# A change to a kernel

A Trainium2 kernel in Tile. Each change is traced through the code before it is run; then its result is given, and at the end why.

## The inputs

From the reference program:

~~~python
D_MODEL = 1024
BATCH = 1
SEQ = 1024
DEPTH = 1
MEM_LEN = 256
HEAD_DIM = 64
NSA_HEADS = 8
NSA_GROUPS = 2
NSA_HPG = NSA_HEADS // NSA_GROUPS
NSA_WIDTH = NSA_HEADS * HEAD_DIM
KV_WIDTH = NSA_GROUPS * HEAD_DIM
CMP_BLOCK = 32
CMP_STRIDE = 16
CMP_HIDDEN = 256
SLC_BLOCK = 64
SLC_TOPK = 16
WINDOW = 512
NSA_Q_BLOCK = 64
FORCE = 1e6
CONV_WIDTH = 512
CONV_KSIZE = 31
MEM_HEADS = 4
MEM_HEAD_DIM = 128
MEM_WIDTH = MEM_HEADS * MEM_HEAD_DIM
N_BRANCH = 3
D_FF = -(-8 * D_MODEL // (3 * 256)) * 256
IN_COLS = NSA_WIDTH + 6 * KV_WIDTH + 3 * NSA_HEADS + 2 * CONV_WIDTH + MEM_WIDTH + N_BRANCH * D_MODEL
RMS_EPS = 1e-6
LN_EPS = 1e-5
kernel_name = "nsa_conformer_memxattn_gated_hybrid"
_drawn_inputs = setup_inputs
def setup_inputs(seed: int = 0) -> dict:
    key = jax.random.key(seed)
    k = jax.random.split(key, 24)
    f32 = jnp.float32
    L = DEPTH
    def nrm(kk, shape, fan_in):
        return jax.random.normal(kk, shape, f32) * (fan_in ** -0.5)
    def gain(kk, shape):
        return 1.0 + 0.02 * jax.random.normal(kk, shape, f32)
    def small(kk, shape):
        return 0.01 * jax.random.normal(kk, shape, f32)
    return {
        "x": jax.random.normal(k[0], (BATCH, SEQ, D_MODEL), f32),
        "mem": jax.random.normal(k[1], (BATCH, MEM_LEN, D_MODEL), f32),
        "norm_mix": gain(k[2], (L, D_MODEL)),
        "w_in": nrm(k[3], (L, D_MODEL, IN_COLS), D_MODEL),
        "nsa_qk_norm": gain(k[4], (L, 4, HEAD_DIM)),
        "cmp_pos": 2.0 * small(k[5], (L, 2, CMP_BLOCK, HEAD_DIM)),
        "cmp_w1": nrm(k[6], (L, 2, CMP_BLOCK * HEAD_DIM, CMP_HIDDEN), CMP_BLOCK * HEAD_DIM),
        "cmp_w2": nrm(k[7], (L, 2, CMP_HIDDEN, HEAD_DIM), CMP_HIDDEN),
        "w_nsa_out": nrm(k[8], (L, NSA_WIDTH, D_MODEL), NSA_WIDTH),
        "conv_w": nrm(k[9], (L, CONV_KSIZE, 1, CONV_WIDTH), CONV_KSIZE),
        "conv_b": small(k[10], (L, CONV_WIDTH)),
        "conv_ln_g": gain(k[11], (L, CONV_WIDTH)),
        "conv_ln_b": small(k[12], (L, CONV_WIDTH)),
        "w_conv_out": nrm(k[13], (L, CONV_WIDTH, D_MODEL), CONV_WIDTH),
        "norm_mem": gain(k[14], (L, D_MODEL)),
        "w_mem_kv": nrm(k[15], (L, D_MODEL, 2 * MEM_WIDTH), D_MODEL),
        "mem_qk_norm": gain(k[16], (L, 2, MEM_HEAD_DIM)),
        "w_mem_out": nrm(k[17], (L, MEM_WIDTH, D_MODEL), MEM_WIDTH),
        "w_out": nrm(k[18], (L, D_MODEL, D_MODEL), D_MODEL),
        "norm_ffn": gain(k[19], (L, D_MODEL)),
        "w_gate": nrm(k[20], (L, D_MODEL, D_FF), D_MODEL),
        "w_up": nrm(k[21], (L, D_MODEL, D_FF), D_MODEL),
        "w_down": nrm(k[22], (L, D_FF, D_MODEL), D_FF),
    }
def setup_inputs(seed=0):
    import zlib
    import numpy as np
    out = dict(_drawn_inputs(seed))
    spreads = {}
    factors = {'norm_mix': 6.408,
     'nsa_qk_norm': 8.0,
     'cmp_pos': 31.723,
     'conv_b': 39.999,
     'conv_ln_g': 32.906,
     'conv_ln_b': 182.206,
     'norm_mem': 8.0,
     'mem_qk_norm': 8.0,
     'norm_ffn': 14.336}
    for name, (base, spread) in spreads.items():
        noise = np.random.default_rng([zlib.crc32(name.encode()), seed]).standard_normal(out[name].shape)
        drawn = base * np.exp(spread * noise) if base else spread * noise
        out[name] = __import__('jax').numpy.asarray(drawn.astype(out[name].dtype))
    for name, factor in factors.items():
        out[name] = (out[name] * factor).astype(out[name].dtype)
    return out
~~~

## The kernel

This version passes the check below. Parts that the changes do not touch are left out, as marked.

~~~python
from contextlib import ExitStack
import concourse.bass as bass
import concourse.tile as tile
from concourse import mybir
from concourse.masks import make_identity
from concourse._compat import with_exitstack
F32 = mybir.dt.float32
F32R = mybir.dt.float32r
BF16 = mybir.dt.bfloat16
AF = mybir.ActivationFunctionType
OP = mybir.AluOpType
AX = mybir.AxisListType
PSUM = bass.MemoryType.PSUM
DRAM = bass.MemoryType.DRAM
P = 128
S = 1024
D = 1024
NT = S // P
KT = D // P
FF = 2816
MEM = 256
NEG = -1.0e30
BIG = 3.0e38
RMS_EPS = 1e-6
LN_EPS = 1e-5
C_Q, C_KC, C_VC, C_KV, C_G, C_A, C_AG, C_QM, C_GM = 0, 512, 640, 768, 1280, 1304, 1816, 2328, 2840
TAPS = 31
FILL, TAP = 2000000, 1000000
ORDER = mybir.DependencyInfo(mybir.DependencyClass.NoSync, mybir.DependencyReason.DATA)
N_EARLY = 12
WB, LAG, SPREAD = 6, 4, 97
TAP_LEAD = 12
N_MAIN, N_W, N_F = 16, 3, 2
# ... lines 34 to 38 left out
):
    nc = tc.nc
    x, mem, out = x[0], mem[0], out[0]
    w_in, w_mem_kv, w_out = w_in[0], w_mem_kv[0], w_out[0]
    w_gate, w_up, w_down = w_gate[0], w_up[0], w_down[0]
    cp = ctx.enter_context(tc.tile_pool(name="consts", bufs=1))
    slabs = ctx.enter_context(tc.tile_pool(name="slabs", bufs=N_MAIN))
    wsp = ctx.enter_context(tc.tile_pool(name="wsp", bufs=N_W))
    wfp = ctx.enter_context(tc.tile_pool(name="wfp", bufs=N_F))
    stage = ctx.enter_context(tc.tile_pool(name="stage", bufs=2))
    t4p = ctx.enter_context(tc.tile_pool(name="t4p", bufs=4))
    t2p = ctx.enter_context(tc.tile_pool(name="t2p", bufs=6))
    fstp = ctx.enter_context(tc.tile_pool(name="fstp", bufs=1))
    fzp = ctx.enter_context(tc.tile_pool(name="fzp", bufs=2))
    smp = ctx.enter_context(tc.tile_pool(name="smp", bufs=12))
    cnt = [3, 3, 1]
    psp = [ctx.enter_context(tc.tile_pool(name=f"psp{i}", bufs=c, space=PSUM)) for i, c in enumerate(cnt)]
    pfp = ctx.enter_context(tc.tile_pool(name="pfp", bufs=8 - sum(cnt), space=PSUM))
    drp = ctx.enter_context(tc.tile_pool(name="drp", bufs=1, space=DRAM))
    count = [0]
    def nm(s):
        count[0] += 1
        return f"{s}_{count[0]}"
    def slab(shape, dt=F32R):
        return slabs.tile([P] + shape, dt, tag="slab", name=nm("slab"))
    def wslab(shape, dt=F32R):
        return wsp.tile([P] + shape, dt, tag="wsl", name=nm("wsl"))
    def fslab(shape, dt=F32R):
        return wfp.tile([P] + shape, dt, tag="fsl", name=nm("fsl"))
    turn = [0, 0, 0]
    def anyslab(shape, dt=F32R):
        turn[0] += 1
        return (fslab if turn[0] % 5 in (2, 4) else wslab)(shape, dt)
    def t4(shape, dt=F32):
        return t4p.tile([P] + shape, dt, tag="t4", name=nm("t4"))
    def t2(shape, dt=F32, p=P):
        return t2p.tile([p] + shape, dt, tag="t2", name=nm("t2"))
    def small(n):
        if n > 8:
            return smp.tile([P, n], F32, tag="smw", name=nm("smw"), bufs=3)
        return smp.tile([P, n], F32, tag="sm", name=nm("sm"))
    order = [i for j in range(max(cnt)) for i, c in enumerate(cnt) if j < c]
    def bank(shape, dt=F32, p=P, at=None):
        if at is None:
            turn[1] += 1
            at = order[turn[1] % len(order)]
        return psp[at].tile([p] + shape, dt, tag=f"ps{at}", name=nm("ps"))
    def fbank(shape, dt=F32, p=P):
        return pfp.tile([p] + shape, dt, tag="pf", name=nm("pf"))
    def anybank(shape, dt=F32, p=P):
        turn[2] += 1
        j = turn[2] % 8
        return fbank(shape, dt, p) if j == 7 else bank(shape, dt, p, order[j])
    def const(shape, dt, name, p=P):
        return cp.tile([p] + shape, dt, tag=name, name=name)
    class low:
        def __init__(self, by):
            self.by = by
        def __enter__(self):
            self.was = tc.cur_priority
            tc.cur_priority = self.was + self.by
        def __exit__(self, *a):
            tc.cur_priority = self.was
    def sub(eng, o, a, b):
        eng.tensor_tensor(o, a, b, op=OP.subtract)
    def split(hi, lo, src, eng=None):
        m = nc.scalar.copy(hi, src)
        return m, (eng or nc.vector).tensor_tensor(lo, src, hi.bitcast(F32), op=OP.subtract)
    roots = []
    def recip_rms(ss, n, eps, w):
        r = small(w)
        roots.append(nc.scalar.activation(r, ss, AF.Sqrt, scale=1.0 / n, bias=eps).ins)
        q = small(w)
        nc.vector.reciprocal(q, r)
        return q
    products = []
    def mm(o, a, b, start, stop):
        m = nc.tensor.matmul(o, a, b, start=start, stop=stop)
        n = 1
        for d in o.shape[1:]:
            n *= d
        products.append((m.ins, n if a.dtype == F32R else 4 * n))
        return m
    def mm3(o, ah, al, bh, bl, start, stop):
        first = mm(o, ah, bh, start, False)
        mm(o, ah, bl, False, False)
        mm(o, al, bh, False, stop)
        return first
    warm = small(1)
    nc.vector.memset(warm, 1.0)
    nc.scalar.activation(warm, warm, AF.Sqrt)
    ident = const([P], F32, "ident")
    make_identity(nc, ident)
    identr = const([P], F32R, "identr")
    nc.vector.tensor_copy(identr, ident)
    ones = const([P], F32, "ones")
    nc.vector.memset(ones, 1.0 / 512)
    strip = const([768], BF16, "strip")
    nc.gpsimd.memset(strip, 0.0)
    nc.gpsimd.affine_select(strip[:, :P], strip[:, :P], pattern=[[1, P]], base=0, channel_multiplier=-1,
                            compare_op=OP.is_gt, fill=NEG)
    nc.gpsimd.affine_select(strip[:, 640:], strip[:, 640:], pattern=[[-1, P]], base=0, channel_multiplier=1,
                            compare_op=OP.is_ge, fill=NEG)
    cmask = const([NT, 64], BF16, "cmask")
    nc.gpsimd.memset(cmask, 0.0)
    nc.gpsimd.affine_select(cmask, cmask, pattern=[[P, NT], [-16, 64]], base=-31, channel_multiplier=1,
                            compare_op=OP.is_ge, fill=NEG)
    rowok = const([1], F32, "rowok")
    nc.gpsimd.memset(rowok, 1.0)
    nc.gpsimd.affine_select(rowok, rowok, pattern=[[0, 1]], base=-31, channel_multiplier=1,
                            compare_op=OP.is_ge, fill=0.0)
    gn = const([4, 64], F32, "gn")
    gm = const([2, P], F32, "gm")
    cw = const([4, TAPS + 3], F32, "cw")
    pos = const([2, 16], F32, "pos")
    w2s = const([2, 2, 64], F32, "w2s")
    gsb = const([NT, 24], F32, "gsb")
    rqm = const([NT, 4], F32, "rqm")
    rqn = const([NT, 8], F32, "rqn")
    kcmp = const([P], F32R, "kcmp")
    vcmp = const([2, P], F32R, "vcmp")
    zd = drp.tile([3, KT, P, S], F32, tag="zd", name="zd")
    ud = drp.tile([4, P, S], F32, tag="ud", name="ud")
    od = drp.tile([4, P, S], F32, tag="od", name="od")
    md = drp.tile([4, P, S], F32, tag="md", name="md")
    qraw = drp.tile([2, NT, P, 512], F32, tag="qraw", name="qraw")
    gcol = const([2 * KT], F32, "gcol")
    def follow(m, i, why):
        tc.add_manual_dep(m.ins, i.name, ORDER, reason=why)
    his = []
    def norm_row(v, after=None):
        ss = small(1)
        m = nc.scalar.activation(t2([D], BF16), v, AF.Square, accum_out=ss)
        if after is not None:
            follow(m, after, "squares between casts")
        r = recip_rms(ss, D, RMS_EPS, 1)
        nc.vector.tensor_scalar(v, v, r, None, op0=OP.mult)
    def turn_pair(src, g0, dests, after=None):
        for kp in range(4):
            b = turned_pair([src[:, tt, :] for tt in range(2)], kp, after)
            hi, lo = dests(kp)
            for kk in range(2):
                g = gcol[:, g0 + 2 * kp + kk:g0 + 2 * kp + kk + 1]
                his.append(nc.scalar.activation(hi[:, kk], b[:, kk], AF.Copy, scale=g).ins)
                nc.vector.scalar_tensor_tensor(lo[:, kk], b[:, kk], g, hi[:, kk].bitcast(F32), op0=OP.mult,
                                               op1=OP.subtract)
    def turned_pair(js, kp, after=None):
        b = bank([2, 256])
        for kk in range(2):
            k = 2 * kp + kk
            for tt in range(2):
                m = nc.tensor.transpose(b[:, kk, tt * P:(tt + 1) * P], js[tt][:, k * P:(k + 1) * P], ident)
                if after is not None:
                    follow(m, after, "tiles by turns with products")
        return b
    XN = [[None] * 4 for _ in range(2)]
    def xn(hl, k, half, a=0, b=512):
        return XN[half][k // 2][:, hl, k % 2, a:b]
    def rows2(src, r0):
        xs = slab([2, D], F32)
        for tt in range(2):
            nc.sync.dma_start(xs[:, tt, :], src[r0 + tt * P:r0 + (tt + 1) * P, :])
        return xs
    def rows_x(tp):
        for tt in range(2):
            norm_row(xin[tp][:, tt, :], his[-1] if tp else None)
    def turn_x(tp):
        half, q = tp // 2, tp % 2
        if q == 0:
            for kp in range(4):
                XN[half][kp] = slab([2, 2, 512])
        turn_pair(xin[tp], 0, lambda kp: tuple(XN[half][kp][:, hl, :, q * 256:(q + 1) * 256] for hl in range(2)),
                  products[-1][0] if tp else None)
    def unit(src, shape, alloc=wslab, eng=None, load=False):
        if alloc is fslab:
            st = fstp.tile([P] + shape, F32, tag="fst", name=nm("fst"))
        else:
            st = stage.tile([P] + shape, F32, tag="st", name=nm("st"))
        ld = nc.sync.dma_start(st, src)
        w = alloc([2] + shape)
        split(w[:, 0], w[:, 1], st, eng)
        return (w, ld.ins) if load else w
    def col_unit(w, c0, n=P, alloc=wslab, eng=None, load=False):
        return unit(w[:, c0:c0 + n].rearrange("(k p) c -> p k c", p=P), [w.shape[0] // P, n], alloc, eng,
                    load)
    def row_units(w, c0, alloc=wslab, eng=None):
        return [unit(w[u * 512:(u + 1) * 512, c0:c0 + 256].rearrange("(k p) c -> p k c", p=P), [4, 256], alloc, eng)
                for u in range(2)]
    def chan_proj(w, half, act=xn, n=P, alloc=bank):
        o = alloc([512])
        for k in range(KT):
            mm3(o[:n], w[:, 0, k, :], w[:, 1, k, :], act(0, k, half), act(1, k, half), k == 0, k == KT - 1)
        return o
    def tok_proj(ws, tp, act=xn, alloc=bank, between=None):
        o = alloc([2, 256])
        for tt in range(2):
            if tt == 1 and between is not None:
                between()
            t = 2 * tp + tt
            half, a = t // 4, (t % 4) * P
            for k in range(KT):
                w = ws[k // 4]
                mm3(o[:, tt, :], act(0, k, half, a, a + P), act(1, k, half, a, a + P), w[:, 0, k % 4, :],
                    w[:, 1, k % 4, :], k == 0, k == KT - 1)
        return o
    def wide_unit(w, c0, u, alloc=wslab):
        st = stage.tile([P, 2, 512], F32, tag="st", name=nm("st"))
        nc.sync.dma_start(st, wide_rows(w, c0, u))
        if alloc is t4:
            w_ = (t4([2, 512], F32R), t4([2, 512], F32R))
        else:
            w_ = alloc([2, 2, 512])
            w_ = (w_[:, 0], w_[:, 1])
        split(w_[0], w_[1], st)
        return w_
    def wide_rows(w, c0, u):
        return w[u * 256:(u + 1) * 256, c0:c0 + 512].rearrange("(k p) c -> p k c", p=P)
# ... lines 256 to 269 left out
    def queries(ws, t, j, stat):
        h = stat.shape[2]
        ps = wide_proj(ws, t)
        raw, sq = t2([512]), t2([h, 512 // h])
        m = nc.scalar.copy(raw, ps)
        if j == 0:
            follow(m, roots[-1], "behind the next rows' roots")
        nc.sync.dma_start(qraw[j, t], raw)
        nc.scalar.activation(sq, ps.rearrange("p (h d) -> p h d", h=h), AF.Square)
        nc.vector.tensor_reduce(stat[:, t, :], sq, axis=AX.X, op=OP.add)
    def stat_rms(stat):
        nc.scalar.activation(stat, stat, AF.Sqrt, scale=stat.shape[2] / 512.0, bias=RMS_EPS)
        nc.vector.reciprocal(stat, stat)
    def heads_norm(v, qn):
        a, h, d = v.shape[1:]
        sq = t2([a, h, d])
        nc.scalar.activation(sq, v, AF.Square)
        ss = small(a * h)
        nc.vector.tensor_reduce(ss, sq.rearrange("p a h d -> p (a h) d"), axis=AX.X, op=OP.add)
        r = recip_rms(ss, d, RMS_EPS, a * h)
        rb = r.rearrange("p (a h) -> p a h", a=a)[:, :, :, None].to_broadcast([P, a, h, d])
        nc.vector.tensor_tensor(qn, v, rb, op=OP.mult)
    def gain_mul(t, g):
        a, h, d = t.shape[1:]
        nc.vector.tensor_tensor(t, t, g[:, None, None, :].to_broadcast([P, a, h, d]), op=OP.mult)
# ... lines 295 to 343 left out
    def tap(ct, s):
        u, acc = U[ct][:, 0], U[ct][:, 1]
        if s == 0:
            return nc.vector.tensor_scalar(acc, u, cw[:, ct, 30:31], cw[:, ct, 31:32], op0=OP.mult, op1=OP.add)
        return nc.vector.scalar_tensor_tensor(acc[:, s:], u[:, :S - s], cw[:, ct, 30 - s:31 - s], acc[:, s:],
                                              op0=OP.mult, op1=OP.add)
# ... lines 350 to 362 left out
    st = stage.tile([P, KT, 24], F32, tag="st", name=nm("st"))
# ... lines 364 to 368 left out
    for half in range(2):
# ... lines 370 to 376 left out
        nc.scalar.activation(gT[:24, c], gT[:24, c], AF.Sigmoid)
    b = bank([NT, 24])
    for t in range(NT):
        nc.tensor.transpose(b[:, t, :], gT[:24, t * P:(t + 1) * P], ident[:24, :24])
    nc.vector.tensor_copy(gsb, b)
    def compress_in(kind, c0):
        w = col_unit(w_in, c0)
        raw = t4([2, 512])
        for half in range(2):
            ps = chan_proj(w, half)
            for g in range(2):
                for par in range(2):
                    o = raw[par * 64:(par + 1) * 64, g, half * 256:(half + 1) * 256]
                    i = ps[g * 64:(g + 1) * 64, par::2]
                    nc.scalar.copy(o, i)
        rv = raw.rearrange("p g (i m) -> p m g i", m=8)
        AB = slab([2, 8, 2, 64], F32)
        A, B = AB[:, 0], AB[:, 1]
        nc.vector.tensor_tensor(A, rv, pos[:, kind, 0:8, None, None].to_broadcast([P, 8, 2, 64]), op=OP.add)
        nc.gpsimd.memset(B[:, :, :, 63:64], 0.0)
        for g in range(2):
            nc.vector.tensor_tensor(B[:, :, g, 0:63], rv[:, :, g, 1:64],
                                    pos[:, kind, 8:16, None].to_broadcast([P, 8, 63]), op=OP.add)
        return A, B
    def compress(kind, A, B):
        ph = [bank([P]) for _ in range(2)]
        for q in range(2):
            w1 = wslab([8, 256], F32)
            nc.sync.dma_start(w1, cmp_w1[0, kind, q * 1024:(q + 1) * 1024, :].rearrange("(m p) j -> p m j", p=P))
            src = B if q else A
            for m in range(8):
                for j in range(2):
                    mm(ph[j], w1[:, m, j * P:(j + 1) * P], src[:, m], q == 0 and m == 0, q == 1 and m == 7)
        hT = t2([2, P])
        for j in range(2):
            nc.scalar.activation(hT[:, j, :], ph[j], AF.Gelu_apprx_tanh)
        return hT
    def compress_out(kind, hT, after=None):
        o = bank([64])
        for j in range(2):
            m = mm(o, hT[:, j, :], w2s[:, kind, j, :], j == 0, j == 1)
            if after is not None:
                follow(m, after, "second layer behind products")
        if kind == 0:
            jk, ss = t2([64]), small(1)
            nc.scalar.activation(jk, o, AF.Square, accum_out=ss)
            r = recip_rms(ss, 64, RMS_EPS, 1)
            kn = t2([64])
            nc.vector.scalar_tensor_tensor(kn, o, r, gn[:, 1, :], op0=OP.mult, op1=OP.mult)
            cat = t2([2, 64], F32R)
            split(cat[:, 0], cat[:, 1], kn)
            return cat
        vr = t2([2, 64], p=64)
        for g in range(2):
            nc.scalar.copy(vr[:, g, :], o[g * 64:(g + 1) * 64, :])
        split(vcmp[:64, :, 0:64], vcmp[:64, :, 64:128], vr)
        nc.scalar.copy(vcmp[64:], vcmp[:64].bitcast(F32))
    def turn_keys(cat, after):
        b = bank([P], F32R)
        follow(nc.tensor.transpose(b, cat.rearrange("p a d -> p (a d)"), identr), after, "turned behind products")
        nc.vector.tensor_copy(kcmp, b.bitcast(F32))
    kin = compress_in(0, C_KC)
    vin = compress_in(1, C_VC)
    hk = compress(0, *kin)
    xs = rows2(mem, 0)
    for tt in range(2):
        norm_row(xs[:, tt, :])
    hv = compress(1, *vin)
    cat = compress_out(0, hk, products[-1][0])
    MN = [slab([2, 4, 256]) for _ in range(2)]
    turn_pair(xs, KT, lambda kp: tuple(MN[kp // 2][:, hl, 2 * (kp % 2):2 * (kp % 2) + 2, :] for hl in range(2)))
    def mn(hl, k, half, a, b):
        return MN[k // 4][:, hl, k % 4, a:b]
    KM = slab([2, 4, 256])
    VM = slab([2, 2, 512])
    for hp in range(2):
        ps = tok_proj(row_units(w_mem_kv, hp * 256), 0, mn).rearrange("p t (h d) -> p t h d", h=2)
        if hp == 0:
            turn_keys(cat, products[-1][0])
            compress_out(1, hv, products[-1][0])
        kn = t2([2, 2, P])
        heads_norm(ps, kn)
        gain_mul(kn, gm[:, 1, :])
        b = bank([2, 256])
        for h in range(2):
            for tt in range(2):
                nc.tensor.transpose(b[:, h, tt * P:(tt + 1) * P], kn[:, tt, h, :], ident)
        split(KM[:, 0, 2 * hp:2 * hp + 2, :], KM[:, 1, 2 * hp:2 * hp + 2, :], b)
    for hp in range(2):
        ps = tok_proj(row_units(w_mem_kv, 512 + hp * 256), 0, mn)
        split(VM[:, 0, :, hp * 256:(hp + 1) * 256], VM[:, 1, :, hp * 256:(hp + 1) * 256], ps)
    msc = float(P) ** -0.5
    def mem_qT(hp, tp):
        qn = t2([2, 2, P])
        nc.sync.dma_start(qn.rearrange("p t h d -> p t (h d)"),
                          qraw[0, 2 * tp:2 * tp + 2, :, hp * 256:(hp + 1) * 256].rearrange("t p c -> p t c"))
        nc.vector.tensor_tensor(qn, qn, rqm[:, 2 * tp:2 * tp + 2, 2 * hp:2 * hp + 2, None].to_broadcast([P, 2, 2, P]),
                                op=OP.mult)
        gain_mul(qn, gm[:, 0, :])
        b = bank([2, 256])
        for h in range(2):
            for tt in range(2):
                nc.tensor.transpose(b[:, h, tt * P:(tt + 1) * P], qn[:, tt, h, :], ident)
        QM = t4([2, 2, 256], F32R)
        split(QM[:, 0], QM[:, 1], b)
        return QM
    def mem_softmax(hp, tp, QM):
        pm = t4([2, 2, 256])
        mx, nb, den, rec = small(4), small(4), small(4), small(4)
        bs = []
        for tt in range(2):
            b = bank([2, 256])
# ... lines 489 to 500 left out
        for tt in range(2):
            for h in range(2):
                j = 2 * tt + h
                nc.gpsimd.tensor_scalar(pm[:, tt, h, :], pm[:, tt, h, :], rec[:, j:j + 1], 1.0,
                                        op0=OP.mult, op1=OP.mult)
        return pm
    def mem_out(hp, tp, pm, after=None):
        pts = []
        for mb in range(2):
            b = bank([2, 256])
            for h in range(2):
                for tt in range(2):
                    m = nc.tensor.transpose(b[:, h, tt * P:(tt + 1) * P], pm[:, tt, h, mb * P:(mb + 1) * P], ident)
                    if after is not None:
                        follow(m, after, "last tiles behind the next products")
            ph, pl = t2([2, 256], F32R), t2([2, 256], F32R)
            split(ph, pl, b)
            pts.append((ph, pl))
        o = bank([2, 256])
        for h in range(2):
            hh = 2 * hp + h
            for mb in range(2):
                ph, pl = pts[mb]
                mm3(o[:, h, :], VM[:, 0, mb, hh * P:(hh + 1) * P], VM[:, 1, mb, hh * P:(hh + 1) * P],
                    ph[:, h, :], pl[:, h, :], mb == 0, mb == 1)
        om = t2([2, 256])
        nc.vector.tensor_copy(om, o)
        nc.sync.dma_start(md[2 * hp:2 * hp + 2, :, tp * 256:(tp + 1) * 256].rearrange("h p t -> p h t"), om)
    def mem_attention(hp, ws):
        QM, pm = {0: mem_qT(hp, 0)}, {}
        for tp in range(5):
            if tp < 3:
                QM[tp + 1] = mem_qT(hp, tp + 1)
            if tp < 4:
                pm[tp] = mem_softmax(hp, tp, QM[tp])
                queries(ws, 4 * hp + tp, 1, rqn)
            if 0 < tp < 4 or tp == 4 and hp == 0:
                mem_out(hp, tp - 1, pm[tp - 1])
        return pm[3]
    ws = [wide_unit(w_in, C_Q, u, alloc=slab if u == 3 else wslab) for u in range(4)]
    mem_attention(0, ws)
    pm3 = mem_attention(1, ws)
    stat_rms(rqn)
    KSW = [slab([2, S]) for _ in range(2)]
    VSW = [slab([NT, 2, P]) for _ in range(2)]
    ws = [wide_unit(w_in, C_KV, u, alloc=t4 if u == 3 else wslab) for u in range(4)]
    def keys(t, cat):
        b = bank([2, 2, P], F32R)
        for j in range(4):
            nc.tensor.transpose(b[:, j // 2, j % 2, :], cat[:, j].rearrange("p a d -> p (a d)"), identr)
        for s in range(2):
            nc.vector.tensor_copy(KSW[s][:, :, t * P:(t + 1) * P], b[:, s].bitcast(F32))
    last = None
    for t in range(NT):
        v = wide_proj(ws, t).rearrange("p (s a g d) -> p s a g d", s=2, a=2, g=2)
        if t == 0:
            mem_out(1, 3, pm3, products[-1][0])
        kn = t2([2, 2, 64])
        heads_norm(v[:, :, 0], kn)
        nc.vector.tensor_tensor(kn, kn, gn[:, 2:4, None, :].to_broadcast([P, 2, 2, 64]), op=OP.mult)
        cat = t2([4, 2, 64], F32R)
        split(cat[:, :, 0, :], cat[:, :, 1, :], kn.rearrange("p s g d -> p (s g) d"))
        for s in range(2):
            split(VSW[s][:, t, :, 0:64], VSW[s][:, t, :, 64:128], v[:, s, 1])
        if last is not None:
            keys(t - 1, last)
        last = cat
    keys(NT - 1, last)
    with low(TAP):
        along = products[first_tap:]
        total, run, j = sum(n for _, n in along), 0, 0
        for m, n in along:
            while j < len(taps) and run * (len(taps) + TAP_LEAD) >= j * total:
                tc.add_manual_dep(tap(*taps[j]).ins, m.name, ORDER, reason="taps along the projections")
# ... lines 575 to 578 left out
    def balanced(n):
        return [n] if n <= 4 else [n - n // 2, n // 2]
    def softmax_tail(i, g, br, h0, den, tiles):
        n = len(tiles)
        rec = small(n)
        nc.vector.reciprocal(rec, den)
        if br == 0 and i == 0:
            nc.vector.tensor_scalar(rec, rec, rowok, None, op0=OP.mult)
        for h in range(n):
            c0 = (4 * g + h0 + h) * 3 + br
            nc.gpsimd.tensor_scalar(tiles[h], tiles[h], rec[:, h:h + 1], gsb[:, i, c0:c0 + 1], op0=OP.mult, op1=OP.mult)
    QS, OB, QN, anchors = {}, {}, {}, []
    def load_q(i):
        QN[i] = t2([8, 64])
        nc.sync.dma_start(QN[i].rearrange("p h d -> p (h d)"), qraw[1, i])
        nc.vector.tensor_tensor(QN[i], QN[i], rqn[:, i, :, None].to_broadcast([P, 8, 64]), op=OP.mult)
    def scores(u):
        i, g, br, hp = u
        if br == 0:
            if g == 0 and i + 1 < NT:
                load_q(i + 1)
            qd = t2([4, 2, 64])
            nc.gpsimd.tensor_tensor(qd, QN[i][:, 4 * g:4 * g + 4, None, :].to_broadcast([P, 4, 2, 64]),
                                    gn[:, 0, None, None, :].to_broadcast([P, 4, 2, 64]), op=OP.mult)
            b = bank([4, P], at=1)
            for h in range(4):
                nc.tensor.transpose(b[:, h, :], qd[:, h].rearrange("p a d -> p (a d)"), ident)
            QT = stage.tile([P, 2, 4, P], F32R, tag="st", name=nm("qt"))
            split(QT[:, 0], QT[:, 1], b)
            QS[(i, g)] = QT
        QT = QS[(i, g)]
        if br == 0:
            mn_, den = small(4), small(4)
            b = bank([4, 64], at=0)
            for h in range(4):
                mm(b[:, h, :], QT[:, 0, h, :], kcmp[:, g * 64:(g + 1) * 64], True, False)
                mm(b[:, h, :], QT[:, 1, h, :], kcmp[:, g * 64:(g + 1) * 64], False, True)
            pc = t2([4, 64])
            tiles = [pc[:, h, :] for h in range(4)]
            for h in range(4):
                nc.vector.tensor_tensor_reduce(tiles[h], b[:, h, :], cmask[:, i, :], op0=OP.add, op1=OP.min,
                                               scale=-0.125, scalar=BIG, accum_out=mn_[:, h:h + 1])
                nc.scalar.activation(tiles[h], tiles[h], AF.Exp, scale=-1.0, bias=mn_[:, h:h + 1],
                                     accum_out=den[:, h:h + 1])
            softmax_tail(i, g, br, 0, den, tiles)
            return tiles
        K = KSW[br - 1]
        k0 = 0 if br == 1 else max(0, i - 4)
        nb = i + 1 - k0
        turn[0] += 1
        pt = (wslab if turn[0] % 5 < 3 else slab)([2, S], F32)
        tiles = [pt[:, h, :nb * P] for h in range(2)]
        mn_, den = small(4), small(2)
        ch = balanced(nb)
        for h in range(2):
            kb, last = k0, None
            for ci, n in enumerate(ch):
                b = bank([512], at=0)[:, :n * P]
                mm(b, QT[:, 0, 2 * hp + h, :], K[:, g, kb * P:(kb + n) * P], True, False)
                mm(b, QT[:, 1, 2 * hp + h, :], K[:, g, kb * P:(kb + n) * P], False, True)
                if ci == len(ch) - 1:
                    m = strip[:, 768 - n * P:]
                elif br == 2:
                    m = strip[:, :n * P]
                else:
                    m = strip[:, P:(n + 1) * P]
                acc = mn_[:, 2 * h + ci:2 * h + ci + 1]
                o = (kb - k0) * P
                nc.vector.tensor_tensor_reduce(tiles[h][:, o:o + n * P], b, m, op0=OP.add, op1=OP.min,
                                               scale=-0.125, scalar=BIG if last is None else last, accum_out=acc)
                last = acc
                kb += n
            nc.scalar.activation(tiles[h], tiles[h], AF.Exp, scale=-1.0, bias=last, accum_out=den[:, h:h + 1])
        softmax_tail(i, g, br, 2 * hp, den, tiles)
        return tiles
    def values(u, tiles):
        i, g, br, hp = u
        if br == 0:
            OB[0] = bank([4, P], at=2)
        o = OB[0]
        if br == 0:
            b = bank([4, P], at=1)
            for h in range(4):
                nc.tensor.transpose(b[:64, h, :], tiles[h], ident)
            pt = t2([4, P], F32R)
            split(pt[:64], pt[64:], b[:64])
            m = mm(o.rearrange("p h q -> p (h q)"), vcmp[:, g, :], pt.rearrange("p h q -> p (h q)"), True, False)
            anchors.append((3, m.ins))
            return
        V = VSW[br - 1]
        k0 = 0 if br == 1 else max(0, i - 4)
        nb = i + 1 - k0
        oh = o[:, 2 * hp:2 * hp + 2, :].rearrange("p h q -> p (h q)")
        for j0 in range(0, nb, 2):
            js = range(j0, min(j0 + 2, nb))
            b = bank([2, 2, P], at=1)
            pt = t4([2, 2, 2 * P], F32R)
            for j in js:
                for h in range(2):
                    nc.tensor.transpose(b[:, j - j0, h, :], tiles[h][:, j * P:(j + 1) * P], ident)
            n = len(js)
            bv = b.rearrange("p j h q -> p j (h q)")
            split(pt[:, 0, :n], pt[:, 1, :n], bv[:, :n])
            for j in js:
                for hl in range(2):
                    m = mm(oh, V[:, k0 + j, g, :], pt[:, hl, j - j0, :], False,
                           br == 2 and hp == 1 and j == nb - 1 and hl == 1)
        anchors.append((WB + nb, m.ins))
        if br == 2 and hp == 1:
            bot = t2([2, 2, P], p=64)
            nc.scalar.copy(bot, o[64:128].rearrange("p (a b) q -> p a b q", b=2))
            oT = t2([2, P])
            for par in range(2):
                nc.vector.tensor_tensor(oT[par * 64:(par + 1) * 64],
                                        o[0:64].rearrange("p (a b) q -> p a b q", b=2)[:, :, par, :],
                                        bot[:, :, par, :], op=OP.add)
            nc.sync.dma_start(od[2 * g:2 * g + 2, :, i * P:(i + 1) * P].rearrange("h p t -> p h t"), oT)
    units = []
    for i in range(NT):
        for g in range(2):
            units += [(i, g, 0, 0), (i, g, 1, 0), (i, g, 1, 1), (i, g, 2, 0), (i, g, 2, 1)]
    load_q(0)
    ahead = []
    for u in units:
        if len(ahead) >= LAG:
            values(*ahead.pop(0))
        ahead.append((u, scores(u)))
    for u_ in ahead:
        values(*u_)
    late = (3 * KT - N_EARLY) * 2 * KT
    total = sum(w_ for w_, _ in anchors)
    spread, run = [], 0
    for w_, ins in anchors:
        run += w_
        while len(spread) < min(late, late * run * 100 // (total * SPREAD)):
            spread.append(ins)
    with low(FILL):
        for n_ in range(3 * KT):
            b_, d_ = n_ // KT, n_ % KT
            w = col_unit(w_in, C_GM + b_ * D + d_ * P, alloc=fslab,
                         eng=nc.vector if n_ < N_EARLY else nc.gpsimd)
            for h_ in range(2):
                ps = fbank([512])
                for k in range(KT):
                    first = mm3(ps, w[:, 0, k, :], w[:, 1, k, :], xn(0, k, h_), xn(1, k, h_), k == 0, k == KT - 1)
                    j = ((n_ - N_EARLY) * 2 + h_) * KT + k
                    if j >= 0:
                        tc.add_manual_dep(first.ins, spread[j].name, ORDER, reason="spread over the attention")
                z = fzp.tile([P, 512], F32, tag="fz", name=nm("fz"))
                nc.scalar.copy(z, ps)
                nc.sync.dma_start(zd[b_, d_, :, h_ * 512:(h_ + 1) * 512], z)
    def layer_norm(units):
        U = [slab([2, S], F32) for _ in range(4)]
        for ct in range(4):
            nc.sync.dma_start(U[ct][:, 1], ud[ct])
        def sum4(part):
            for a, b_ in ((0, 1), (2, 3), (0, 2)):
                i0 = U[a][:, part] if (a, b_) != (0, 2) else U[0][:, 0]
                i1 = U[b_][:, part] if (a, b_) != (0, 2) else U[2][:, 0]
                nc.vector.tensor_tensor(U[a][:, 0], i0, i1, op=OP.add)
                yield
        halves = [slice(half * 512, (half + 1) * 512) for half in range(2)]
        yield from sum4(1)
        for c in halves:
            pm_ = anybank([512])
            mm(pm_, ones, U[0][:, 0, c], True, True)
            for ct in range(4):
                nc.vector.tensor_tensor(U[ct][:, 1, c], U[ct][:, 1, c], pm_, op=OP.subtract)
# ... lines 747 to 751 left out
        for c in halves:
            pv = anybank([512])
            mm(pv, ones, U[0][:, 0, c], True, True)
            rs = t2([512])
            nc.scalar.activation(rs, pv, AF.Sqrt, scale=1.0, bias=LN_EPS)
# ... lines 757 to 768 left out
    acc = [slab([2, S], F32) for _ in range(4)]
    MG = [[None] * 4 for _ in range(2)]
# ... lines 771 to 773 left out
    for n_, (br, wt) in enumerate(branches):
        ins = nxt
        for dp in range(4):
# ... lines 777 to 781 left out
            for d_ in (2 * dp, 2 * dp + 1):
# ... lines 783 to 788 left out
                for half in range(2):
# ... lines 790 to 802 left out
                    if n_ == 2:
# ... lines 804 to 806 left out
                        split(m[:, 0, d_ % 2, :], m[:, 1, d_ % 2, :], a)
    def mg(hl, k, half, a, b):
        return MG[half][k // 2][:, hl, k % 2, a:b]
    hd = drp.tile([4, P, 2, D], F32, tag="hd", name="hd")
    FH = FF // P // 2
    ad = drp.tile([FF // P, P, S], F32, tag="ad", name="ad")
    ads = drp.tile([4, FH, P, 512], F32, tag="ads", name="ads")
    def emit_act(f, half, a):
        nc.sync.dma_start(ad[f][:, half * 512:(half + 1) * 512], a)
    def left_low(f, a0, a1):
        s_ = t2([512])
        sub(nc.gpsimd, s_, a0, a1)
        nc.sync.dma_start(ads[2, f], s_)
    def left_high(f, a0, a1):
        k = f - FH
        s_ = slab([4, 512], F32)
        nc.sync.dma_start(s_[:, 0], ad[k][:, 512:])
        nc.sync.dma_start(s_[:, 1], ad[k][:, :512])
        nc.gpsimd.tensor_tensor(s_[:, 0], a1, s_[:, 0], op=OP.add)
        sub(nc.gpsimd, s_[:, 1], s_[:, 0], s_[:, 1])
        sub(nc.gpsimd, s_[:, 2], a0, s_[:, 1])
        nc.sync.dma_start(ads[0, k], s_[:, 0])
        nc.sync.dma_start(ads[1, k], s_[:, 1])
        nc.sync.dma_start(ads[3, k], s_[:, 2])
    def gate_up(f):
        return [col_unit(w, f * P, alloc=anyslab) for w in (w_gate, w_up)]
    def plain(f, half, w):
        pg = chan_proj(w[0], half, alloc=anybank)
        s_ = t2([512])
        nc.scalar.activation(s_, pg, AF.Silu)
        pu = chan_proj(w[1], half, alloc=anybank)
        nc.vector.tensor_tensor(s_, pu, s_, op=OP.mult)
        emit_act(f, half, s_)
        return s_
    T = [[None] * 2 for _ in range(4)]
    raw, held, last = [None, None], [[], []], []
    def sb_fz():
        return fzp.tile([P, 2, 256], F32, tag="fz", name=nm("fz"))
    js = [[None] * 2 for _ in range(4)]
    def scale_h(t):
        ss = small(1)
        nc.vector.tensor_tensor(ss, sq2[t][:, 0:1], sq2[t][:, 1:2], op=OP.add)
        r = recip_rms(ss, D, RMS_EPS, 1)
        js[t // 2][t % 2] = t4([D])
        nc.vector.scalar_tensor_tensor(js[t // 2][t % 2], H[t // 2][:, t % 2, :], r, gff, op0=OP.mult, op1=OP.mult)
    def norm_h(tp):
# ... lines 853 to 857 left out
        at = []
        def turned(kp):
            b = turned_pair(js[tp], kp)
            at.append(split(XN[half][kp][:, 0, :, c], XN[half][kp][:, 1, :, c], b))
            return b
        def keep(n, j, v, c=c):
            if T[n][j] is None:
                T[n][j] = slab([2, 2, 512])
            two = split(T[n][j][:, 0, :, c], T[n][j][:, 1, :, c], v)
            if last:
                for pair_ in last:
                    for m, behind in zip(two, pair_):
                        tc.add_manual_dep(m.ins, behind.ins.name, ORDER, reason="sums' parts behind the rows'")
# ... lines 871 to 897 left out
    H = [None] * 4
    gff = fstp.tile([P, D], F32, tag="fst", name="gff")
    nc.sync.dma_start(gff, norm_ffn.to_broadcast([P, D]))
    sq2 = [small(2) for _ in range(NT)]
    def out_units(c):
        return [unit(w_out[u * 256:(u + 1) * 256, c * 512:(c + 1) * 512].rearrange("(k p) c -> p k c", p=P), [2, 512],
                     alloc=anyslab) for u in range(4)]
# ... lines 905 to 938 left out
    def pieces(f):
        st = []
        for w in (w_gate, w_up):
            r = stage.tile([P, 2, 4, P], F32, tag="st", name=nm("st"))
# ... lines 943 to 951 left out
        if f % 2 == 0:
            A, S12, S34 = (wslab([2, 2, 4, P]) for _ in range(3))
            U = fstp.tile([P, 2, 4, P], F32R, tag="fst", name=nm("u2"))
            U = (U[:, 0], U[:, 1])
        else:
            A, S12, S34 = (al([2, 2, 4, P]) for al in (fslab, fslab, slab))
            U = tuple(fzp.tile([P, 4, P], F32R, tag="fz", name=nm("u2")) for _ in range(2))
# ... lines 959 to 963 left out
    def product(w, o):
        ps = anybank([512])
        for k in range(4):
            mm3(ps, w(0, k), w(1, k), o(0, k), o(1, k), k == 0, k == 3)
        return ps
    def seven(f, A, S12, S34, U):
        def wt(t, n_):
            return lambda hl, k: t[:, hl, n_, k, :]
        def xb(half, u):
            return lambda hl, k: xn(hl, 4 * u + k, half)
        def ts(n_):
            return lambda hl, k: T[n_][k // 2][:, hl, k % 2, :]
        def plus(o, a_, b_):
            nc.vector.tensor_tensor(o, a_, b_, op=OP.add)
# ... lines 978 to 999 left out
    cols = [slice(0, 512), slice(512, 1024)]
    chain = [slab([2, 2, 512], F32) for _ in range((FH + 1) // 2)]
    pools = ([0, 0, 0, 2], [1, 1, 1, None])
    X, Y = [[fbank([512]) if i is None else bank([512], at=i) for i in at] for at in pools]
    H = [slab([2, D], F32) for _ in range(4)]
    def ch(k):
        return chain[k // 2][:, k % 2]
    def src2():
        turn[0] += 1
        if turn[0] % 3:
            return t4([2, 512])
        return stage.tile([P, 2, 512], F32, tag="st", name=nm("st"))
    def wq(k, kh, dh):
        f = kh * FH + k
        return w_down[f * P:(f + 1) * P, cols[dh]]
    def aq(k, th, kh):
        return ad[kh * FH + k][:, cols[th]]
    def pair(dst, left, right):
        nc.sync.dma_start(dst[:, 0], left)
        nc.sync.dma_start(dst[:, 1], right)
        return dst
    def one(src):
        r = t2([512])
        nc.sync.dma_start(r, src)
        return r
    def p1(k):
        if k in (3, 5, 7, 9):
            tp = (k - 3) // 2
            nc.sync.dma_start(H[tp], hd[tp])
        return pair(src2(), aq(k, 0, 0), wq(k, 0, 0))
    def p5(k):
        c = pair(ch(k), ads[0, k], wq(k, 0, 1))
        sub(nc.vector, c[:, 1], c[:, 1], one(wq(k, 0, 0)))
        return c
    def p6(k):
        c = ch(k)
        nc.sync.dma_start(c[:, 0], ads[1, k])
        sub(nc.vector, c[:, 1], one(wq(k, 1, 1)), c[:, 1])
        return c
    def p3(k):
        return pair(src2(), ads[3, k], wq(k, 1, 1))
    def p7(k):
        c = pair(src2(), ads[2, k], wq(k, 1, 1))
        sub(nc.vector, c[:, 1], c[:, 1], one(wq(k, 0, 1)))
        return c
    def p2(k):
        return pair(src2(), aq(k, 0, 1), wq(k, 1, 0))
    def p4(k):
        c = pair(src2(), aq(k, 1, 1), wq(k, 1, 0))
        sub(nc.vector, c[:, 1], c[:, 1], ch(k)[:, 1])
        return c
    def product(B, srcs, start, last=False):
        def operand(k):
            s_ = srcs(k)
            o = anyslab([2, 2, 512])
            split(o[:, 0], o[:, 1], s_)
            return o
        def run(k, t, o):
            r = slice(t * P, (t + 1) * P)
            ah, al, bh, bl = o[:, 0, 0, r], o[:, 1, 0, r], o[:, 0, 1], o[:, 1, 1]
            for j, (a_, b_) in enumerate(((ah, bh), (ah, bl), (al, bh))):
                nc.tensor.matmul(B[t], a_, b_, start=start and k == 0 and j == 0, stop=k == FH - 1 and j == 2,
                                 skip_group_check=True)
# ... lines 1063 to 1072 left out
    def into(B, th, dh, final):
        for t in range(4):
            tp = 2 * (t // 2) + th
            h = H[tp][:, t % 2, cols[dh]]
            nc.vector.tensor_tensor(h, B[t], h, op=OP.add)
            if final:
                r0 = tp * 256 + t % 2 * P
                nc.sync.dma_start(out[r0:r0 + P, cols[dh]], h)
# ... lines 1081 to 1094 left out
_INS = ["x", "mem", "norm_mix", "w_in", "nsa_qk_norm", "cmp_pos", "cmp_w1", "cmp_w2", "w_nsa_out", "conv_w", "conv_b",
        "conv_ln_g", "conv_ln_b", "w_conv_out", "norm_mem", "w_mem_kv", "mem_qk_norm", "w_mem_out", "w_out",
        "norm_ffn", "w_gate", "w_up", "w_down"]
_OUTS = [((1, 1024, 1024), "float32")]
def kernel(**inputs):
# ... lines 1100 to 1106 left out
    for name in _INS:
        a = _np.ascontiguousarray(inputs[name])
        arrays[f"in_{name}_dram"] = a
        args.append(nc.dram_tensor(f"in_{name}_dram", a.shape, _mybir.dt.from_np(a.dtype), kind="ExternalInput").ap())
    for i, (shape, dtype) in enumerate(_OUTS):
        dt = _mybir.dt.from_np(_np.dtype(dtype))
        args.append(nc.dram_tensor(f"out_{i}_dram", shape, dt, kind="ExternalOutput").ap())
# ... lines 1114 to 1118 left out
~~~

## The check

Each version is built for the chip and then run in the instruction-level simulator with its race detector on. The run must end, and the outputs must be finite and agree with the reference within bounds. A version can fail by a data race, a semaphore race, a deadlock, NaN or inf, wrong values, a read of memory that it has not written, or a refusal by the build. The simulator fills memory that was never written with NaN and refuses most reads of bytes that still belong to an earlier tile. Tile gives a tile its slot at its first write; tiles of one tag take their slots in the order in which the code first writes them, while other ready work may be reordered; a deadlock over slots is found when the kernel is built.

## Change 1, to the kernel above

~~~diff
--- before.py
+++ after.py
@@ -51,7 +51,7 @@
     fstp = ctx.enter_context(tc.tile_pool(name="fstp", bufs=1))
     fzp = ctx.enter_context(tc.tile_pool(name="fzp", bufs=2))
     smp = ctx.enter_context(tc.tile_pool(name="smp", bufs=12))
-    cnt = [3, 3, 1]
+    cnt = [3, 2, 2]
     psp = [ctx.enter_context(tc.tile_pool(name=f"psp{i}", bufs=c, space=PSUM)) for i, c in enumerate(cnt)]
     pfp = ctx.enter_context(tc.tile_pool(name="pfp", bufs=8 - sum(cnt), space=PSUM))
     drp = ctx.enter_context(tc.tile_pool(name="drp", bufs=1, space=DRAM))
@@ -155,7 +155,7 @@
     gsb = const([NT, 24], F32, "gsb")
     rqm = const([NT, 4], F32, "rqm")
     rqn = const([NT, 8], F32, "rqn")
-    kcmp = const([P], F32R, "kcmp")
+    kcmp = const([2, 64], F32R, "kcmp")
     vcmp = const([2, P], F32R, "vcmp")
     zd = drp.tile([3, KT, P, S], F32, tag="zd", name="zd")
     ud = drp.tile([4, P, S], F32, tag="ud", name="ud")
@@ -423,8 +423,9 @@
             r = recip_rms(ss, 64, RMS_EPS, 1)
             kn = t2([64])
             nc.vector.scalar_tensor_tensor(kn, o, r, gn[:, 1, :], op0=OP.mult, op1=OP.mult)
-            cat = t2([2, 64], F32R)
-            split(cat[:, 0], cat[:, 1], kn)
+            cat = t2([2, 2, 64], F32R)
+            split(cat[:, 0, 0], cat[:, 1, 0], kn)
+            nc.vector.tensor_copy(cat[:, :, 1], cat[:, :, 0].bitcast(F32))
             return cat
         vr = t2([2, 64], p=64)
         for g in range(2):
@@ -432,9 +433,13 @@
         split(vcmp[:64, :, 0:64], vcmp[:64, :, 64:128], vr)
         nc.scalar.copy(vcmp[64:], vcmp[:64].bitcast(F32))
     def turn_keys(cat, after):
-        b = bank([P], F32R)
-        follow(nc.tensor.transpose(b, cat.rearrange("p a d -> p (a d)"), identr), after, "turned behind products")
-        nc.vector.tensor_copy(kcmp, b.bitcast(F32))
+        b = bank([2, P], F32R)
+        for hl in range(2):
+            follow(nc.tensor.transpose(b[:, hl], cat[:, hl].rearrange("p a d -> p (a d)"), identr), after,
+                   "turned behind products")
+        for g in range(2):
+            r = slice(g * 64, g * 64 + 64)
+            nc.vector.tensor_copy(kcmp[r], b[r, :, r].bitcast(F32))
     kin = compress_in(0, C_KC)
     vin = compress_in(1, C_VC)
     hk = compress(0, *kin)
@@ -547,7 +552,7 @@
     def keys(t, cat):
         b = bank([2, 2, P], F32R)
         for j in range(4):
-            nc.tensor.transpose(b[:, j // 2, j % 2, :], cat[:, j].rearrange("p a d -> p (a d)"), identr)
+            nc.tensor.transpose(b[:, j // 2, j % 2, :], cat[:, j // 2, j % 2].rearrange("p g d -> p (g d)"), identr)
         for s in range(2):
             nc.vector.tensor_copy(KSW[s][:, :, t * P:(t + 1) * P], b[:, s].bitcast(F32))
     last = None
@@ -558,8 +563,8 @@
         kn = t2([2, 2, 64])
         heads_norm(v[:, :, 0], kn)
         nc.vector.tensor_tensor(kn, kn, gn[:, 2:4, None, :].to_broadcast([P, 2, 2, 64]), op=OP.mult)
-        cat = t2([4, 2, 64], F32R)
-        split(cat[:, :, 0, :], cat[:, :, 1, :], kn.rearrange("p s g d -> p (s g) d"))
+        cat = t2([2, 2, 2, 64], F32R)
+        split(cat[:, :, 0], cat[:, :, 1], kn)
         for s in range(2):
             split(VSW[s][:, t, :, 0:64], VSW[s][:, t, :, 64:128], v[:, s, 1])
         if last is not None:
@@ -592,70 +597,84 @@
         QN[i] = t2([8, 64])
         nc.sync.dma_start(QN[i].rearrange("p h d -> p (h d)"), qraw[1, i])
         nc.vector.tensor_tensor(QN[i], QN[i], rqn[:, i, :, None].to_broadcast([P, 8, 64]), op=OP.mult)
-    def scores(u):
-        i, g, br, hp = u
+    def pair_scores(banks, QT, h, cols):
+        for j, (ql, kl) in enumerate(((0, 0), (0, 1), (1, 0))):
+            for g in range(2):
+                r = slice(g * 64, g * 64 + 64)
+                m = nc.tensor.matmul(banks[g], QT[r, ql, h, :], cols[kl][r], start=j == 0, stop=j == 2,
+                                     tile_position=(g * 64, 0))
+                products.append((m.ins, 0))
+    def scores(i, br, hp):
         if br == 0:
-            if g == 0 and i + 1 < NT:
+            if i + 1 < NT:
                 load_q(i + 1)
             qd = t2([4, 2, 64])
-            nc.gpsimd.tensor_tensor(qd, QN[i][:, 4 * g:4 * g + 4, None, :].to_broadcast([P, 4, 2, 64]),
+            nc.gpsimd.tensor_tensor(qd, QN[i].rearrange("p (g h) d -> p h g d", g=2),
                                     gn[:, 0, None, None, :].to_broadcast([P, 4, 2, 64]), op=OP.mult)
             b = bank([4, P], at=1)
             for h in range(4):
-                nc.tensor.transpose(b[:, h, :], qd[:, h].rearrange("p a d -> p (a d)"), ident)
+                nc.tensor.transpose(b[:, h, :], qd[:, h].rearrange("p g d -> p (g d)"), ident)
             QT = stage.tile([P, 2, 4, P], F32R, tag="st", name=nm("qt"))
             split(QT[:, 0], QT[:, 1], b)
-            QS[(i, g)] = QT
-        QT = QS[(i, g)]
+            QS[i] = QT
+        QT = QS[i]
         if br == 0:
-            mn_, den = small(4), small(4)
-            b = bank([4, 64], at=0)
+            bs = [bank([4, 64], at=0) for g in range(2)]
             for h in range(4):
-                mm(b[:, h, :], QT[:, 0, h, :], kcmp[:, g * 64:(g + 1) * 64], True, False)
-                mm(b[:, h, :], QT[:, 1, h, :], kcmp[:, g * 64:(g + 1) * 64], False, True)
-            pc = t2([4, 64])
-            tiles = [pc[:, h, :] for h in range(4)]
-            for h in range(4):
-                nc.vector.tensor_tensor_reduce(tiles[h], b[:, h, :], cmask[:, i, :], op0=OP.add, op1=OP.min,
-                                               scale=-0.125, scalar=BIG, accum_out=mn_[:, h:h + 1])
-                nc.scalar.activation(tiles[h], tiles[h], AF.Exp, scale=-1.0, bias=mn_[:, h:h + 1],
-                                     accum_out=den[:, h:h + 1])
-            softmax_tail(i, g, br, 0, den, tiles)
-            return tiles
+                pair_scores([b[:, h, :] for b in bs], QT, h, [kcmp[:, hl, :] for hl in range(2)])
+            out = []
+            for g in range(2):
+                mn_, den = small(4), small(4)
+                pc = t2([4, 64])
+                tiles = [pc[:, h, :] for h in range(4)]
+                for h in range(4):
+                    nc.vector.tensor_tensor_reduce(tiles[h], bs[g][:, h, :], cmask[:, i, :], op0=OP.add, op1=OP.min,
+                                                   scale=-0.125, scalar=BIG, accum_out=mn_[:, h:h + 1])
+                    nc.scalar.activation(tiles[h], tiles[h], AF.Exp, scale=-1.0, bias=mn_[:, h:h + 1],
+                                         accum_out=den[:, h:h + 1])
+                softmax_tail(i, g, br, 0, den, tiles)
+                out.append(((i, g, 0, 0), tiles))
+            return out
         K = KSW[br - 1]
         k0 = 0 if br == 1 else max(0, i - 4)
         nb = i + 1 - k0
-        turn[0] += 1
-        pt = (wslab if turn[0] % 5 < 3 else slab)([2, S], F32)
-        tiles = [pt[:, h, :nb * P] for h in range(2)]
-        mn_, den = small(4), small(2)
+        pts = []
+        for g in range(2):
+            turn[0] += 1
+            pts.append((wslab if turn[0] % 5 < 3 else slab)([2, S], F32))
+        tiles = [[pt[:, h, :nb * P] for h in range(2)] for pt in pts]
+        mn_, den = [small(4) for g in range(2)], [small(2) for g in range(2)]
         ch = balanced(nb)
         for h in range(2):
-            kb, last = k0, None
+            kb, last = k0, [None, None]
             for ci, n in enumerate(ch):
-                b = bank([512], at=0)[:, :n * P]
-                mm(b, QT[:, 0, 2 * hp + h, :], K[:, g, kb * P:(kb + n) * P], True, False)
-                mm(b, QT[:, 1, 2 * hp + h, :], K[:, g, kb * P:(kb + n) * P], False, True)
+                bs = [bank([512], at=0)[:, :n * P] for g in range(2)]
+                pair_scores(bs, QT, 2 * hp + h, [K[:, hl, kb * P:(kb + n) * P] for hl in range(2)])
                 if ci == len(ch) - 1:
                     m = strip[:, 768 - n * P:]
                 elif br == 2:
                     m = strip[:, :n * P]
                 else:
                     m = strip[:, P:(n + 1) * P]
-                acc = mn_[:, 2 * h + ci:2 * h + ci + 1]
                 o = (kb - k0) * P
-                nc.vector.tensor_tensor_reduce(tiles[h][:, o:o + n * P], b, m, op0=OP.add, op1=OP.min,
-                                               scale=-0.125, scalar=BIG if last is None else last, accum_out=acc)
-                last = acc
+                for g in range(2):
+                    acc = mn_[g][:, 2 * h + ci:2 * h + ci + 1]
+                    nc.vector.tensor_tensor_reduce(tiles[g][h][:, o:o + n * P], bs[g], m, op0=OP.add, op1=OP.min,
+                                                   scale=-0.125, scalar=BIG if last[g] is None else last[g],
+                                                   accum_out=acc)
+                    last[g] = acc
                 kb += n
-            nc.scalar.activation(tiles[h], tiles[h], AF.Exp, scale=-1.0, bias=last, accum_out=den[:, h:h + 1])
-        softmax_tail(i, g, br, 2 * hp, den, tiles)
-        return tiles
+            for g in range(2):
+                nc.scalar.activation(tiles[g][h], tiles[g][h], AF.Exp, scale=-1.0, bias=last[g],
+                                     accum_out=den[g][:, h:h + 1])
+        for g in range(2):
+            softmax_tail(i, g, br, 2 * hp, den[g], tiles[g])
+        return [((i, g, br, hp), tiles[g]) for g in range(2)]
     def values(u, tiles):
         i, g, br, hp = u
         if br == 0:
-            OB[0] = bank([4, P], at=2)
-        o = OB[0]
+            OB[g] = bank([4, P], at=2)
+        o = OB[g]
         if br == 0:
             b = bank([4, P], at=1)
             for h in range(4):
@@ -693,16 +712,13 @@
                                         o[0:64].rearrange("p (a b) q -> p a b q", b=2)[:, :, par, :],
                                         bot[:, :, par, :], op=OP.add)
             nc.sync.dma_start(od[2 * g:2 * g + 2, :, i * P:(i + 1) * P].rearrange("h p t -> p h t"), oT)
-    units = []
-    for i in range(NT):
-        for g in range(2):
-            units += [(i, g, 0, 0), (i, g, 1, 0), (i, g, 1, 1), (i, g, 2, 0), (i, g, 2, 1)]
     load_q(0)
     ahead = []
-    for u in units:
-        if len(ahead) >= LAG:
-            values(*ahead.pop(0))
-        ahead.append((u, scores(u)))
+    for i in range(NT):
+        for br, hp in ((0, 0), (1, 0), (1, 1), (2, 0), (2, 1)):
+            while len(ahead) >= LAG:
+                values(*ahead.pop(0))
+            ahead += scores(i, br, hp)
     for u_ in ahead:
         values(*u_)
     late = (3 * KT - N_EARLY) * 2 * KT
~~~

### Trace

1. The hunks, in order.
 - `cnt` goes from [3, 3, 1] to [3, 2, 2]: PSUM tags ps0, ps1 and ps2 get 3, 2 and 2 banks, and pf keeps 8 − 7 = 1.
 - `kcmp` goes from [P, 128] to [P, 2, 64]; its bytes per partition do not change.
 - `compress_out` makes `cat` [P, 2, 2, 64] and copies the first half of the third axis.
 - `turn_keys` makes two transposes into `b` [P, 2, 128] and two copies into `kcmp`.
 - `keys` and its caller lay `cat` out as (s, hi/lo, g, d).
 - `pair_scores` issues row-tiled matmuls over 64 partitions.
 - `scores` handles both groups in one call and returns two units.
 - `values` keys `OB` by g.
 - The driver loop pops until fewer than LAG units remain, then adds two.

2. `order` is rebuilt from `cnt`. For j = 0 it gives 0, 1, 2; for j = 1 it gives 0, 1, 2; for j = 2 it gives 0. The length is 7, so `anybank`, which indexes `order[j]` for j in 0..6 and uses pf for 7, stays in range. Eight banks in total are still claimed.

3. Compressed keys: who writes each byte of `kcmp`? `split(cat[:, 0, 0], cat[:, 1, 0], kn)` fills both parts at copy 0, and `tensor_copy(cat[:, :, 1], ...)` fills copy 1. Each transpose takes [P, 128] with columns (copy, d). The row index of `cat` is g*64 + block, so the transposed column range `r` selects group g and the partition range `r` selects one copy of d. `kcmp[r]` for g = 0 and 1 covers all 128 partitions, both parts. The source and destination have the same partitions. Every byte is written, with the right group.

4. Window and selected keys: `kn` is [P, 2, 2, 64], and `cat[:, :, 0]` has the same shape with axes s, g, d. In `keys`, j = 0..3 reads `cat[:, s, hl]`, 128 columns (g, d), into `b[:, s, hl]`. `KSW[s]` thus has hi/lo on axis 1 and g on the partitions, 64 each. `K[:, hl, ...][r]` then names group g. The layout agrees.

5. Queries: `QN[i].rearrange("p (g h) d -> p h g d", g=2)` gives [P, 4, 2, 64]. Each transpose puts g = 0 at partitions 0-63 and g = 1 at 64-127. `QT[r, ql, h, :]` selects the group's query. The three products hi·hi, hi·lo and lo·hi replace the earlier ones, with a true query no longer duplicated over 128 rows. The values agree.

6. Is the row tiling legal? Operands start at 0 and 64, and `tile_position=(g * 64, 0)` agrees, with output from partition 0. The Trainium skill's PSUM page states that different row tiles must not write one bank at once, and that Tile's tracking orders two TensorE writes by queue only. `banks[0]` and `banks[1]` come from two separate `bank(..., at=0)` tiles, and live tiles have different banks. With three ps0 slots both fit. In the compressed branch four heads share each bank, but each head's group closes with `stop` before the next head's `start`, and all writes in that bank are from one row tile. That closes the conflict.

7. Slots in the attention: `ahead` holds 2, 4, then 3 + 2 = 5. Among five consecutive values of `turn[0]`, three use `wslab`, which has 3 slots, and two use `slab`. Older holders are popped by `values`, traced before the new `scores`. Pool wsl therefore fits. How many slabs the conv part still holds depends partly on omitted lines, so the slab total is not formed.

8. Accumulators: `OB[0]` and `OB[1]` need two ps2 tiles at once; ps2 now has two. For i + 1, `values((i+1, 0, 0, 0))` comes after all of group 0's units of i, with the copy of `o` to `bot` and the add. ps1 tiles in `scores` and `values` are transient, each consumed by a split before a third is needed. Two slots suffice there.

9. Other users of fixed pools: does the reduction of ps1 break a place the diff does not edit? The down projection has
 `pools = ([0, 0, 0, 2], [1, 1, 1, None])`
 `X, Y = [[fbank([512]) if i is None else bank([512], at=i) for i in at] for at in pools]`.
 X asks for three ps0 and one ps2: 3 and 2 slots, which fits. Y asks for three ps1 and one pf. ps1 has two slots. With the old `cnt` of 3 it fitted exactly.

10. Must Y[0], Y[1] and Y[2] be live together? `into` walks `for t in range(4)` and reads `B[t]` after accumulation. In `run`, the start is at `k == 0 and j == 0` and the stop at `k == FH - 1`, with FH = 11, so every B[t] accumulates over eleven operands. The loop calling `run` is left out. Could it finish Y[0] over all k before it first writes Y[2]? `operand(k)` makes an `anyslab([2, 2, 512])`, which comes from `wsl` (3) or `fsl` (2): five slots for eleven operands. Each operand serves all four t through `r = slice(t * P, (t + 1) * P)`. An order with t outside would have to keep eleven operands or rebuild them, and a rebuild through `p5` and `p6`, which overwrite `ch(k)`, would not give the same operand. So t is inside k, at least for the early k.

11. The first trip with B = Y: k = 0, t = 0 writes Y[0] and takes ps1 slot one; t = 1 writes Y[1] and takes slot two; t = 2 writes Y[2] and needs a third. A slot frees only after all accessors of Y[0] or Y[1], which include their k = 10 matmuls and the `into` read. Those matmuls need operands 1..10. The operand slots number five, and operand 0 is held until its t = 2 matmuls have run, which wait for Y[2]. By the same token every later operand is held by its own t = 2 matmul, so at most five operands exist and k = 10 is never reached. Reordering by the scheduler does not help: the cycle is Y[2] → release of Y[0] → operand 10 → release of earlier operands → Y[2].

12. Forecast: the score layout, row tiles and accumulators hold up. The one fault is three simultaneous ps1 accumulators in a pool cut to two. It is independent of schedule and should be met as a slot deadlock while the kernel is being built. The omitted calling loop in `product` leaves a small doubt, as does the builder's acceptance of `tile_position`.

Verdict before the run: it deadlocks (chance of passing: 3 in 100).

### Result

The version deadlocked.

~~~text
DeadlockException: Deadlock detected!
Tile st_2415_14335 (needed by I-14336, InstDMACopy from kernel.py::1034) is waiting for a slot of tag 'st' of pool 'stage' (bufs=2); all of that tag's slots are held by st_2403_14227, st_2409_14281.
Tile t4_2411_14299 (needed by I-14300, InstDMACopy from kernel.py::1034) is waiting for a slot of tag 't4' of pool 't4p' (bufs=4); all of that tag's slots are held by t4_2399_14191, t4_2401_14209, t4_2405_14245, t4_2407_14263.
Tile ps_2327_13542 (needed by I-13768, InstMatmult from kernel.py::1077) is waiting for a slot of tag 'ps1' of pool 'psp1' (bufs=2); all of that tag's slots are held by ps_2325_13540, ps_2326_13541.
Tile fsl_2366_13859 (needed by I-13860, InstTensorCopy from kernel.py::105) is waiting for a slot of tag 'fsl' of pool 'wfp' (bufs=2); all of that tag's slots are held by fsl_2356_13759, fsl_2362_13819.
Tile wsl_2368_13879 (needed by I-13880, InstTensorCopy from kernel.py::105) is waiting for a slot of tag 'wsl' of pool 'wsp' (bufs=3); all of that tag's slots are held by wsl_2358_13779, wsl_2360_13799, wsl_2364_13839.
Tile t2_2422_14400 (needed by I-14401, InstDMACopy from kernel.py::1039) is waiting for a slot of tag 't2' of pool 't2p' (bufs=6); all of that tag's slots are held by t2_2387_14074, t2_2389_14093, t2_2391_14112, t2_2393_14131, t2_2395_14150, t2_2397_14169.
If the tiles on a line above must be live at the same time, raise bufs= for their tag or give some of them another tag.
  line 1130, in kernel: with _tile.TileContext(nc, schedule_with_timeline_sim=True) as tc:
~~~

## Trying a fix

Step 11 found it: ps_2327_13542, wanted by matmul I-13768, is Y[2]; ps_2325_13540 and ps_2326_13541, Y[0] and Y[1], hold both ps1 slots. The wsl and fsl lines are its operand queue. Y[2] must use the second ps2 slot, free beside X[3].

~~~diff
--- before.py
+++ after.py
@@ -1016,5 +1016,5 @@
     cols = [slice(0, 512), slice(512, 1024)]
     chain = [slab([2, 2, 512], F32) for _ in range((FH + 1) // 2)]
-    pools = ([0, 0, 0, 2], [1, 1, 1, None])
+    pools = ([0, 0, 0, 2], [1, 1, 2, None])
     X, Y = [[fbank([512]) if i is None else bank([512], at=i) for i in at] for at in pools]
     H = [slab([2, D], F32) for _ in range(4)]
~~~

X now takes three ps0 and one ps2, and Y takes two ps1, one ps2 and pf. That equals the counts 3, 2, 2 and 1, so all eight accumulators can be live. Earlier attention banks are released before this point. The remaining risk is a value, race or tile-position fault in the row-tiled scores, hidden so far because the build stopped; the trace's layout argument makes it small. Chance of passing: 88 in 100.

The patched version passed the check.

The run confirms that Y[2] in the second `ps2` slot breaks the cycle, and that the row-tiled scores pass this check; the patched version was not run on a chip. The patch cures the fault for the check and gives up no part of the change. Entries `[0, 0, 0, 1]` and `[1, 2, 2, None]` would fit the same counts by arithmetic, but were not run.

## Why change 1 failed

Accumulators that stay open together under one tag need as many slots as there are of them. The rule follows from the code: a slot is free only after the last access to its tile, and here each such access lies beyond operands that wait for the missing accumulator. Before the change, `cnt = [3, 3, 1]` gave `ps1` three slots, which protected the fixed list for `Y`.

On a chip. The build stops while the instructions are being ordered, so no program exists and nothing reaches a chip.

The trace in hindsight. The forecast was right for the right cause: step 9 found the shortage and step 11 traced the cycle; its five operand slots match the message.

Step 6 mixes two sources. The Trainium skill's PSUM page gives the ban on different row tiles in one bank at once; that Tile leaves two TensorE accesses in queue order is true, but it is a property of Tile and should not be credited to that page.

Step 5 is too strong where it says that the values agree. The two earlier products ran over 128 rows with hi and lo keys stacked, so they also held lo·lo, which the change drops. The scores therefore agree within the bounds of the check, as the pass shows, and not exactly.

Recounted and correct: seven banks in `order`, `ahead` at 2, 4, 5, and FH = 11. Step 10 inferred the loop order in `product`, whose calling loop is left out; both runs are consistent with it. One of its supports is false: a second call of `p5` reloads both halves of `ch(k)` from `ads[0, k]` and `wq(k, 0, 1)` and subtracts `wq(k, 0, 0)` again, which gives the same operand. A repeated `p6` does differ, because it reads the `c[:, 1]` that it overwrites.

Step 7 left the slab total open. The patched version keeps the slab allocations, the `tile_position` and the paired `scores` lines, and its pass settles those doubts for the check. No second fault showed.

To carry over. When a change moves PSUM slots between tags, list every user of those tags in the whole kernel, whether by `bank(..., at=i)` or through `order`, including blocks the diff does not touch, and count the tiles that must be live at once under each tag against the new counts.
